# A change to a kernel

A Trainium2 kernel in Tile. Each change is traced through the code before it is run; then its result is given, and at the end why.

## The inputs

From the reference program:

~~~python
D_MODEL = 1024
BATCH = 1
SEQ = 1024
DEPTH = 1
DEC_BATCH = 8
DEC_SEQ = 4
PAST_LEN = 2048
PAGE_SIZE = 128
HEAD_DIM = 64
N_HEADS_ATTN = 8
N_HEADS_RWKV = 8
C_ATTN = N_HEADS_ATTN * HEAD_DIM
C_RWKV = N_HEADS_RWKV * HEAD_DIM
DILATIONS = ((128, 1), (512, 4), (2048, 16))
MAX_WINDOW = 2048
N_BUCKETS = 32
MAX_DISTANCE = 2048
LORA_DECAY = 32
LORA_ICLR = 32
LORA_GATE = 64
COLS_RWKV = 3 * C_RWKV + LORA_DECAY + LORA_ICLR + LORA_GATE
D_IN = 3 * C_ATTN + COLS_RWKV
PEER_HEADS = 8
PEER_KEYS = 128
PEER_EXPERTS = PEER_KEYS * PEER_KEYS
PEER_QDIM = 256
PEER_HALF = PEER_QDIM // 2
PEER_TOPK = 16
PEER_CHUNK = 256
NORM_EPS = 1e-6
GN_EPS = 64e-5
NEG_INF = -1e30
ATTN_SCALE = HEAD_DIM ** -0.5
kernel_name = 'hymba_dilated_rwkv7_peer_step'
~~~

The reference program's inputs, by name, type and shape:

~~~text
x_prompt: float32 [1, 1024, 1024]
x_sample: float32 [8, 4, 1024]
c_prompt: float32 [1, 1024]
c_sample: float32 [8, 1024]
cache_k_win: float32 [1, 8, 2048, 8, 64]
cache_v_win: float32 [1, 8, 2048, 8, 64]
state_wkv: float32 [1, 8, 8, 64, 64]
state_shift: float32 [1, 8, 1664]
ada_w: float32 [1, 1024, 6144]
ada_b: float32 [1, 6144]
norm1_g: float32 [1, 1024]
norm2_g: float32 [1, 1024]
w_in: float32 [1, 1024, 3200]
q_norm_g: float32 [1, 64]
k_norm_g: float32 [1, 64]
rel_bias: float32 [32, 8]
mu_shift: float32 [1, 1664]
w0: float32 [1, 512]
w_w2: float32 [1, 32, 512]
a0: float32 [1, 512]
w_a2: float32 [1, 32, 512]
w_g2: float32 [1, 64, 512]
k_k: float32 [1, 512]
k_a: float32 [1, 512]
r_k: float32 [1, 8, 64]
lnx_g: float32 [1, 512]
lnx_b: float32 [1, 512]
w_out: float32 [1, 1024, 1024]
w_peer_q: float32 [1, 1024, 2048]
peer_sub_keys: float32 [1, 8, 2, 128, 128]
expert_u: float32 [1, 16384, 1024]
expert_v: float32 [1, 16384, 1024]
~~~

## The kernel

This version passes the check below. Parts that the changes do not touch are left out, as marked.

~~~python
import itertools
import math
from contextlib import ExitStack
import numpy as np
import concourse.bass as bass
import concourse.tile as tile
from concourse import mybir
from concourse._compat import with_exitstack
FT = mybir.dt.float32
FR = mybir.dt.float32r
I32 = mybir.dt.int32
U32 = mybir.dt.uint32
AF = mybir.ActivationFunctionType
OP = mybir.AluOpType
AX = mybir.AxisListType
D = 1024
T = 1024
NS = 32
N = T + NS
NT = T // 128
KD = D // 128
H = 8
C = 64
WA = 512
CR = 1664
NCR = CR // 128
DIN = 3 * WA + CR
NQ = 2048
TOPK = 16
BIG = -1.0e30
FAR = 384
NEAR = 512
NKEY = FAR + NEAR
# ... lines 34 to 39 stand in the diff
POOL_LO = (1, 2, 3, 4, 5, 6, 7, 8, 9)
EARLY = 1
SPREAD = ("gp", "sc", "sc", "gp")
NCAND = sum(a * b for _, a, b in RECTS)
def _bucket(d):
    d = np.asarray(d, dtype=np.int64)
    safe = np.maximum(d, 1) / 16
    large = 16 + (np.log(safe) / math.log(2048 / 16) * 16).astype(np.int64)
    return np.where(d < 16, d, np.minimum(large, 31))
def _mult(d):
    d = np.asarray(d)
    m = ((d >= 0) & (d <= 128)).astype(np.int64)
    m += (d >= 0) & (d <= 512) & (d % 4 == 0)
    m += (d >= 0) & (d <= 2048) & (d % 16 == 0)
    return m
def _shape_constants():
# ... lines 56 to 73 left out
    out["iota128"] = np.repeat(np.arange(128, dtype=f)[None], 128, 0)
# ... lines 75 to 109 left out
def _ap(t, offset, ap):
    return bass.AP(tensor=t.tensor, offset=t.offset + offset, ap=ap)
class _Meter:
    def __init__(self):
        self.e = dict.fromkeys(("ve", "sc", "gp", "te", "dma"), 0.0)
# ... lines 115 to 121 left out
    def add(self, eng, op, out, args):
        n = 1
        for x in out.shape[1:]:
            n *= x
        if "dma" in op:
            gathered = op.startswith("indirect")
            if gathered:
                self.e["gp"] += 1040.0
            cost = 1456.0 if gathered else 100.0 + 4.0 * n * out.shape[0] / 360.0
            self.e["dma"] = max(self.e["dma"], self.t0) + cost
            if gathered:
                self.t = max(self.t, self.e["dma"])
            return
        if eng == "te":
            cost = n * 0.425 + 8 if args.dtype == FR else n * 1.67 + 5
        elif eng == "ve":
            cost = 60 + n * 1.04
        elif eng == "sc":
            cost = 180 + n * 0.8
        else:
            cost = 100 + n * 2.0
        if self.chained:
            end = max(self.e[eng], self.t) + cost
            self.t = end
        else:
            end = max(self.e[eng], self.t0) + cost
            self.t = max(self.t, end)
        self.e[eng] = end
# ... lines 150 to 166 left out
def tile_hybrid_step(ctx, tc, ins, outs):
    nc = tc.nc
    A = ins
    meter = _Meter()
    ve, sc, gp, te, sy = (_Metered(meter, n, e) for n, e in (("ve", nc.vector), ("sc", nc.scalar), ("gp", nc.gpsimd),
                                                               ("te", nc.tensor), ("sy", nc.sync)))
    def open_pool(es, name, side="left"):
        return es.enter_context(tc.tile_pool(name=name, bufs=1, side=side, reuse_waits="tile"))
    def open_psum(es, name, side="left", **tags):
        pool = es.enter_context(tc.tile_pool(name=name, bufs=1, space=bass.MemoryType.PSUM, side=side, reuse_waits="tile"))
# ... lines 177 to 179 left out
    const = open_pool(ctx, "const")
    dram = ctx.enter_context(tc.tile_pool(name="dram", bufs=1, space=bass.MemoryType.DRAM))
    def load(pool, name, shape=None, src=None):
        src = A["c_" + name] if src is None else src
# ... lines 184 to 186 left out
    def split(src, hi, lo, eng=None):
        sc.copy(hi, src)
        (eng or ve).tensor_tensor(lo, src, hi.bitcast(FT), op=OP.subtract)
    def piece(pool, src, kn, eng, bufs, wbufs):
        w = pool.tile([128, 1024], FT, tag="w", name="w", bufs=wbufs).rearrange("p (k c) -> p k c", k=kn)
        sy.dma_start(w, src)
        hl = [pool.tile([128, 1024], FR, tag=f"w{x}", name=f"w{x}", bufs=bufs).rearrange("p (k c) -> p k c", k=kn) for x in "hl"]
        split(w, *hl, eng=eng)
        return hl
    def mm3(out, l, r, first, last):
        if len(l) == 1:
            te.matmul(out, l[0], r[0], start=first, stop=last)
            return
        te.matmul(out, l[0], r[0], start=first, stop=False)
        te.matmul(out, l[0], r[1], start=False, stop=False)
        te.matmul(out, l[1], r[0], start=False, stop=last)
    ident = load(const, "ident")
    def rsqrt(pool, x, scale, bias, shape, name, floor=None):
# ... lines 205 to 207 left out
        if floor is None:
            ve.tensor_scalar(v, x, scale, bias, op0=OP.mult, op1=OP.add)
# ... lines 210 to 213 left out
        ve.tensor_tensor(z, y, y, op=OP.mult)
        ve.scalar_tensor_tensor(z, v, -0.5, z, op0=OP.mult, op1=OP.mult)
        ve.scalar_tensor_tensor(y, z, 1.5, y, op0=OP.add, op1=OP.mult)
        return y
    par = load(const, "par", src=A["par"])
# ... lines 219 to 221 left out
    def weave(*streams, fill=(), ahead=AHEAD):
        t0 = meter.t
        live = [[g, chained, t0, False] for g, chained in streams] + [[g, False, t0, True] for g in fill]
        while any(not s[3] for s in live):
            s = min(live, key=lambda s: s[2])
            meter.begin(s[2], s[1])
            try:
                if fill and not s[3]:
                    with tc.high_priority(offset=ahead):
                        next(s[0])
                else:
                    next(s[0])
                s[2] = meter.t
            except StopIteration:
                live.remove(s)
            meter.t = min((s[2] for s in live), default=meter.t)
            yield
        meter.t = max(meter.t, meter.busy())
# ... lines 240 to 242 left out
    mod_d = dram.tile([9, 6 * D], FT, name="mod_d")
    qkv_d = [dram.tile([NT + 1, 128, WA], FT, name=f"{x}_d") for x in "qkv"]
    pb_d = dram.tile([NCR, 128, N + 1], FT, name="pb_d")
    mix_d = dram.tile([KD, 128, N], FT, name="mix_d")
    x1_d = dram.tile([NT + 1, 128, D], FT, name="x1_d")
    h2_d = dram.tile([NT + 1, 128, D], FT, name="h2_d")
    wq_d = dram.tile([8, 128, KD, 256], FT, name="wq_d")
    bias_d = dram.tile([H, 1152], FT, name="bias_d")
    skew_d = dram.tile([H, 128, T], FT, name="skew_d")
    eids, gates = {}, {}
    def open_picked(es, name, tiles, ring=None):
        pa = open_pool(es, name)
        eid, gate = (_Ring(lambda i, x=x, dt=dt: pa.tile([128, 128], dt, tag=x, name=f"{x}{i}", bufs=ring or len(tiles)))
                     for x, dt in (("eid", I32), ("gate", FT)))
        for i in tiles:
            eids[i], gates[i] = eid, gate
# ... lines 259 to 262 left out
    def mod_rows(pool, seg, i, tag, n, bufs=1):
# ... lines 264 to 283 left out
    def ada_rows(pa, pp, scT, r, bufs):
        ps = pp("ada")
        for k in range(KD):
            for g in range(4):
                if g % 2 == 0:
                    w = pa.tile([128, 1024], FT, tag="adaw", name="adaw", bufs=bufs)
                    c0 = (4 * r + g) * 512
# ... lines 291 to 295 left out
        bias = pa.tile([128, 512], FT, tag="adab", name="adab", bufs=2)
        for g in range(4):
            c0 = (4 * r + g) * 512
            sy.dma_start(bias[32 * g:32 * g + 32, :], _ap(A["ada_b"], c0, [[0, 32], [1, 512]]))
        md = pa.tile([128, 512], FT, tag="md", name="md", bufs=2)
        ve.tensor_tensor(md, ps, bias, op=OP.add)
# ... lines 302 to 306 left out
        for g in range(4):
            c0 = (4 * r + g) * 512
# ... lines 309 to 323 left out
        sc.activation(out, pt, AF.Identity, scale=ab[:, 0, k, 0:1], bias=ab[:, 1, k, 0:1])
# ... lines 325 to 344 left out
    def norm_in(pa, pp, tiles, put):
# ... lines 346 to 356 left out
        c0 = NS if tiles[0] == NT else 0
        for k in range(KD):
# ... lines 359 to 362 left out
            hf = pa.tile([128, 512], FT, tag="hf", name="hf", bufs=2)
# ... lines 364 to 366 left out
    def project(pw, pp, hT, tiles, bufs=3, wbufs=2, rbufs=1, engs=(gp,)):
# ... lines 368 to 377 left out
        for ch in [12] + list(range(4, 8)) + list(range(0, 4)) + list(range(8, 12)):
# ... lines 379 to 393 left out
        for which in (1, 0, 2):
            for half in range(2):
                hc = slice(half * 256, half * 256 + 256)
                wp = [w_in(which * WA + half * 256, 4 * q, 4) for q in range(2)]
                row = pw.tile([128, nt, 256], FT, tag="row", name="row", bufs=rbufs)
# ... lines 399 to 466 left out
        ps = pp("rw")
# ... lines 468 to 474 left out
        ps = pp("rw")
# ... lines 476 to 507 left out
        ve.tensor_tensor(o, o, bv, op=OP.add)
        ve.tensor_tensor(o, o, g, op=OP.mult)
# ... lines 510 to 512 left out
    def rwkv_prompt(pp, side, qs):
        n = 256
        both = (0, 1)
        for qi in qs:
            t0 = 256 * qi
            with ExitStack() as es:
                pf = open_pool(es, "rwf", side)
# ... lines 520 to 608 left out
                with ExitStack() as e3:
# ... lines 610 to 630 left out
                    tv = pm.tile([128, 16, 32], FT, name="tv")
# ... lines 632 to 652 left out
                def chunk(j, gq, ych, py):
# ... lines 654 to 670 left out
                    for c in range(2):
                        cs = slice(64 * c, 64 * c + 64)
# ... lines 673 to 694 left out
                    px = pp("rw")
# ... lines 696 to 699 left out
                    px = pp("rw")
                    for h in range(4):
                        te.matmul(px[:, h * 128:(h + 1) * 128], R["BD"][:, j, 4 * gq + h], rt[:, h], start=True, stop=True)
                    x1 = T2("ar", 2)
                    sc.copy(x1, h4(px))
                    yield
                    px = pp("rw")
# ... lines 707 to 711 left out
                    px = pp("rw")
# ... lines 713 to 740 left out
                    for c in range(2):
                        s0, s1 = R["S"][c], R["S"][1 - c]
                        cs = slice(64 * c, 64 * c + 64)
# ... lines 744 to 779 left out
    def attn_bias(pa, pp):
# ... lines 781 to 797 left out
        for h in range(H):
# ... lines 799 to 801 left out
            for c in range(2):
                cs = slice(512 * c, 512 * c + 512)
# ... lines 804 to 808 left out
    def attn_prompt(pp, side, tiles, nb=None, pa=None, wide=False):
        with ExitStack() as es:
# ... lines 811 to 814 left out
            nb = nb or (3 if nkt < 4 else 2)
            live = {}
            def pair(p):
                ch = slice(p * 128, (p + 1) * 128)
# ... lines 819 to 837 left out
            def scores(p, j, h):
                vr, kT, qm, bt = live[p]
                nk = 128 * (tiles[j] + 1)
                st = pa.tile([128, L], FT, tag="st", name="st", bufs=nb)
                mx = pa.tile([128, 2], FT, tag="mx", name="mx", bufs=4)
                if h == 0:
                    live[p, j] = pa.tile([128, 2], FT, tag="rs", name="rs", bufs=4)
                npc = (nk + 511) // 512
                for c in range(npc):
                    k0, k1 = 512 * c, min(nk, 512 * c + 512)
                    ps = pp("at")
                    te.matmul(ps[:, :k1 - k0], qm[:, h, j * 128:(j + 1) * 128], kT[:, k0:k1], start=True, stop=True)
                    b0 = L - nk + k0
                    ve.tensor_tensor_reduce(out=st[:, k0:k1], in0=ps[:, :k1 - k0], in1=bt[:, h, b0:b0 + k1 - k0],
                                            scale=-1.0, scalar=3.0e38 if c == 0 else mx[:, 0:1],
                                            op0=OP.add, op1=OP.min, accum_out=mx[:, c:c + 1])
                sc.activation(st[:, :nk], st[:, :nk], AF.Exp, scale=-1.0, bias=mx[:, npc - 1:npc],
                              accum_out=live[p, j][:, h:h + 1])
                live[p, j, h] = st
# ... lines 857 to 905 left out
    def attn_sample(pp, side, pa=None):
        with ExitStack() as es:
# ... lines 908 to 917 left out
            HK = NKS // 2
# ... lines 919 to 938 left out
            for g in range(2):
# ... lines 940 to 946 left out
                for c in range(2):
                    cs = slice(c * HK, (c + 1) * HK)
# ... lines 949 to 993 left out
                for kb in range(0, 8, 2):
                    for b in range(4):
                        cols_b = slice(32 * b, 32 * b + 32)
                        m = min(2, 7 - kb)
                        vt = pa.tile([128, 2, WA], FT, tag="cvt", name="cvt", bufs=NCV)
                        sy.dma_start(vt[:, :m], A["vc"][4 * g + b, kb * 128:(kb + m) * 128, :].rearrange("(a p) c -> p a c", a=m))
# ... lines 1000 to 1013 left out
                ve.tensor_reduce(o2, om.rearrange("p (q e) c -> p (e c) q", e=2), axis=AX.X, op=OP.add)
# ... lines 1015 to 1026 left out
    samp_d = dram.tile([8, H, 4, 6, C], FT, name="samp_d")
    ys_d = dram.tile([8, H, 4, C], FT, name="ys_d")
    def rwkv_sample(pp, side):
        n = NS
        with ExitStack() as es:
            pf = open_pool(es, "rwsf", side)
            g, bv = (pf.tile([128, 4, NS], FT, name=x) for x in ("gs", "bvs"))
            e2 = ExitStack()
            pm = open_pool(e2, "rws", side)
            pv = pm.tile([128, NCR, 8, 4], FT, name="pv")
            raw = pm.tile([128, NCR, NS], FT, name="raws")
            shT = load(pm, "shT", src=A["shT"])
# ... lines 1039 to 1053 left out
            for p in range(4):
                sc.activation(sqk[:, p], xs[:, 4 + p], AF.Square, scale=P("kk", p))
            rn = key_norms(pm, pp, sqk, n, 1)
            yield
            for p in range(4):
                psl = slice(p * 128, (p + 1) * 128)
# ... lines 1060 to 1067 left out
                sc.activation(ta, ps[:, :n], AF.Tanh, scale=0.5, bias=R["half_a0"][:, p:p + 1])
# ... lines 1069 to 1082 left out
                for j, x in enumerate((kk, kka, k2, r)):
# ... lines 1084 to 1094 left out
            pm = open_pool(es, "rwss", side)
            st = pm.tile([128, 32, C], FT, name="st")
            sy.dma_start(st.rearrange("p a b -> p (a b)"), A["state"])
            vec = pm.tile([128, 4, 5, C], FT, tag="vec", name="vec", bufs=1)
            vv = pm.tile([128, 4, 32], FT, name="vv")
            for e in range(2):
                ps_ = slice(64 * e, 64 * e + 64)
                sy.dma_start(vec[ps_].rearrange("p t x c -> p t (x c)"), _ap(samp_d, 0, [[SX, 64], [6 * C, 4], [1, 5 * C]]))
                sy.dma_start(vv[ps_], _ap(samp_d, 5 * C + 32 * e, [[SX, 64], [6 * C, 4], [1, 32]]))
# ... lines 1104 to 1109 left out
            for t in range(4):
                ve.tensor_tensor(t1, st, bc(1, t), op=OP.mult)
                ve.tensor_reduce(sa, t1, axis=AX.X, op=OP.add, negate=True)
                gp.tensor_tensor(st, st, bc(0, t), op=OP.mult)
                yield
                gp.tensor_tensor(t1, sa[:, :, None].to_broadcast(full), bc(2, t), op=OP.mult)
                gp.tensor_tensor(st, st, t1, op=OP.add)
                yield
                gp.tensor_tensor(t1, vv[:, t, :, None].to_broadcast(full), bc(3, t), op=OP.mult)
                gp.tensor_tensor(st, st, t1, op=OP.add)
                yield
                ve.tensor_tensor(t1, st, bc(4, t), op=OP.mult)
                ve.tensor_reduce(yv[:, t], t1, axis=AX.X, op=OP.add)
# ... lines 1123 to 1132 left out
    def weights(pa, src, bufs=NW):
# ... lines 1134 to 1138 left out
    def shared_banks(pp, tiles):
        bk = [pp("mm") for _ in range((len(tiles) + 1) // 2)]
        return {i: (bk[j // 2][:, 256 * (j % 2):256 * (j % 2) + 256], j % 2 == 0) for j, i in enumerate(tiles)}
    def project_out(pa, pp, tiles, new_x1, new_h2, bufs=NW):
        ms, x1s = {}, {}
        for j, i in enumerate(tiles):
            n, c0 = rows(i), col0(i)
            ms[i] = pa.tile([128, KD, n], FT, tag=f"m{j}", name="m", bufs=1)
            sy.dma_start(ms[i], mix_d[:, :, c0:c0 + n].rearrange("k p t -> p k t"))
            x1s[i] = new_x1(i)
            sy.dma_start(x1s[i][:n], A["x"][NS + 128 * i:NS + 128 * i + 128, :] if i < NT else A["x"][:NS, :])
        yield
        for cq in range(4):
            s_ = slice(256 * cq, 256 * cq + 256)
            g1s = {}
            for i in tiles:
# ... lines 1155 to 1157 left out
                if i == NT:
                    for b in range(8):
                        sy.dma_start(g1[4 * b:4 * b + 4, :], _ap(mod_d, (1 + b) * 6 * D + 2 * D + 256 * cq, [[0, 4], [1, 256]]))
                else:
                    sy.dma_start(g1, _ap(mod_d, 2 * D + 256 * cq, [[0, 128], [1, 256]]))
# ... lines 1163 to 1165 left out
            for k, w in weights(pa, lambda k: _ap(A["w_out"], k * 128 * D + 256 * cq, [[D, 128], [128 * D, 2], [1, 256]]), bufs):
# ... lines 1167 to 1169 left out
            for i in tiles:
                n = rows(i)
                t = pa.tile([128, 256], FT, tag="tr", name="t", bufs=1)
# ... lines 1173 to 1175 left out
        for j, i in enumerate(tiles):
            n, x1 = rows(i), x1s[i]
# ... lines 1178 to 1180 left out
            t = pa.tile([128, D], FT, tag=tag, name="t2", bufs=1)
            sc.activation(t[:n], x1[:n], AF.Square, accum_out=ss[:n])
            sy.dma_start(x1_d[i, :n, :], x1[:n])
            rs = rsqrt(pa, ss, 1.0 / D, 1e-6, [128, 1], "n2r")
            t = pa.tile([128, D], FT, tag=tag, name="t2", bufs=1)
            sc.activation(t[:n], x1[:n], AF.Identity, scale=rs[:n])
            yield
            h2 = new_h2(i)
            while h2 is None:
                meter.t += 500.0
                yield
                h2 = new_h2(i)
            if i == NT:
                pt = pp("mm")
                for k in range(KD):
                    te.transpose(pt[:, k * n:(k + 1) * n], t[:n, k * 128:(k + 1) * 128], ident[:n, :n])
                scaled_sample(h2.rearrange("p k (b s) -> p k b s", s=4), pt[:, :KD * n], ab2)
            else:
                for q in range(2):
                    pt = pp("mm")
                    for k in range(4):
# ... lines 1202 to 1208 stand in the diff
                    for k in range(4):
                        te.transpose(pt[:n, k * 128:(k + 1) * 128], h2[:, 4 * q + k], ident)
                    sc.copy(t[:n, 512 * q:512 * q + 512], pt[:n])
                sy.dma_start(h2_d[i, :n, :], t[:n])
            yield
    def fold_keys(pa, pp, bufs):
        for hp_ in range(16):
            sk = pa.tile([128, 128], FT, tag="sk", name="sk", bufs=bufs)
            sy.dma_start(sk, A["skT"][:, hp_])
            w = pa.tile([128, D], FT, tag="wpT", name="wpT", bufs=bufs)
            sy.dma_start(w, A["wpT"][hp_])
            st = pa.tile([128, KD, 128], FT, tag="wst", name="wst", bufs=bufs)
            for q in range(2):
# ... lines 1222 to 1228 left out
    def route_scores(pa, pp, h2, tops, bufs=NW):
        whole = [i for i in h2 if i < NT]
        for g in range(8):
            ps = shared_banks(pp, whole)
            q = g % 4
            if NT in h2 and q == 0:
                quarters = pp("mm")
            for k, w in weights(pa, lambda k: wq_d[g, :, k:k + 2], bufs):
                for i in whole:
                    te.matmul(ps[i][0], h2[i][:, k], w, start=k == 0 and ps[i][1], stop=k == KD - 1, skip_group_check=True)
                if NT in h2:
                    te.matmul(quarters[NS * q:NS * q + NS, :256], h2[NT][:, k], w, start=k == 0, stop=k == KD - 1,
# ... lines 1241 to 1243 left out
            if NT in h2 and q == 3:
                best(pa, quarters, tops[0][NT], tops[1][NT], g // 4)
            yield
    def best(pa, ps, v, iu, g):
        r = pa.tile([128, 2, 128], FT, tag="tr", name="tr", bufs=1)
# ... lines 1249 to 1253 left out
        for x, sx, _ in two:
            ve.max_index(iu[:, x, :8], v[:, x, :8], sx)
        for x, _, rx in two:
            ve.max(v[:, x, 8:], rx)
        for x, _, rx in two:
            ve.max_index(iu[:, x, 8:], v[:, x, 8:], rx)
    def open_tops(es, name, tiles, side="left", ring=None):
        pa = open_pool(es, name, side)
        make = lambda x, dt: _Ring(lambda i: pa.tile([128, 16, TOPK], dt, tag=x, name=f"{x}{i}", bufs=ring or len(tiles)))
        return make("tv", FT), make("ti", U32)
    def open_pick(es, side="left"):
        pa = open_pool(es, "pick", side)
        return pa, load(pa, "place")
    def route_pick(pick, tops, i, eng=ve):
        pa, place = pick
        nh = H if i < NT else 2
        v, iu = (x[i][:, :2 * nh] for x in tops)
        eid, gate = (x[i][i][:, :TOPK * nh] for x in (eids, gates))
        fi = pa.tile([128, 16, TOPK], FT, tag="tf", name="tf", bufs=1)[:, :2 * nh]
        ve.tensor_copy(fi, iu)
        v4 = v.rearrange("p (h a) k -> p h a k", a=2)
        f4 = fi.rearrange("p (h a) k -> p h a k", a=2)
        ve.tensor_scalar(f4[:, :, 0], f4[:, :, 0], 128.0, None, op0=OP.mult)
        cand = pa.tile([128, TOPK, NCAND], FT, tag="tq", name="tc", bufs=2)[:, :nh]
        cid = pa.tile([128, H, NCAND], FT, tag="td", name="td", bufs=1)[:, :nh]
        o = 0
        for i0, ni, nj in RECTS:
            for x, y in ((cand, v4), (cid, f4)):
                ve.tensor_tensor(x[:, :, o:o + ni * nj].rearrange("p h (i j) -> p h i j", i=ni),
                                 y[:, :, 0, i0:i0 + ni, None].to_broadcast([128, nh, ni, nj]),
                                 y[:, :, 1, None, :nj].to_broadcast([128, nh, ni, nj]), op=OP.add)
            o += ni * nj
        code = cid.bitcast(I32)
        ve.tensor_tensor(code, cid, place[:, None, :].to_broadcast([128, nh, NCAND]), op=OP.add)
        top = pa.tile([128, H, TOPK], FT, tag="tt", name="tt", bufs=1)[:, :nh]
        pu = pa.tile([128, H, TOPK], U32, tag="tp", name="tp", bufs=1)[:, :nh]
        r = pa.tile([128, TOPK, NCAND], FT, tag="tq", name="ts", bufs=2)[:, :nh]
        for h in range(nh):
            ve.max(top[:, h, :8], cand[:, h])
        for h in range(nh):
            ve.match_replace(r[:, h], top[:, h, :8], cand[:, h], -3.0e38)
        for h in range(nh):
            ve.max_index(pu[:, h, :8], top[:, h, :8], cand[:, h])
        for h in range(nh):
            ve.max(top[:, h, 8:], r[:, h])
        for h in range(nh):
            ve.max_index(pu[:, h, 8:], top[:, h, 8:], r[:, h])
        yield
        pf = pa.tile([128, H, TOPK], I32, tag="te", name="te", bufs=1)[:, :nh]
        ve.tensor_scalar(pf, pu.bitcast(I32), 14, None, op0=OP.logical_shift_left)
        sh = [128, TOPK, NCAND]
        eqs = []
        for h in range(nh + 1):
            if h < nh:
                eq = pa.tile(sh, I32, tag="tq", name="tq", bufs=2)
                eqs.append(eq)
                eng.tensor_tensor(eq, code[:, h, None, :].to_broadcast(sh), pf[:, h, :, None].to_broadcast(sh), op=OP.subtract)
            if h:
                ve.tensor_reduce(eid[:, TOPK * (h - 1):TOPK * h], eqs[h - 1].bitcast(U32), axis=AX.X, op=OP.min)
                yield
        gs = pa.tile([128, H], FT, tag="th", name="th", bufs=1)[:, :nh]
        gv = gate.rearrange("p (h k) -> p h k", h=nh)
        ve.tensor_tensor(gv, top, top[:, :, :1].to_broadcast([128, nh, TOPK]), op=OP.subtract)
        sc.activation(gate, gate, AF.Exp)
        ve.tensor_reduce(gs, gv, axis=AX.X, op=OP.add)
        ve.reciprocal(gs, gs)
        ve.tensor_tensor(gv, gv, gs[:, :, None].to_broadcast([128, nh, TOPK]), op=OP.mult)
        yield
    def gathered(gat, table, idx):
        t = gat.tile([128, D], FT, tag="row", name="row", bufs=NROW)
        gp.indirect_dma_start(out=t, out_offset=None, in_=table,
                              in_offset=bass.IndirectOffsetOnAxis(ap=idx, axis=0))
        return t
    def expert_dots(gat, pg, eid, gate, h2, npick):
        hp2 = pg("gh", D)
        sc.copy(hp2, h2)
        co = gat.tile([128, 128], FT, tag="co", name="co", bufs=2)
        dots[eid.tensor.name] = co
        for j in range(npick):
            t = gathered(gat, A["expert_u"], eid[:, j:j + 1])
            ve.tensor_tensor_reduce(out=t, in0=t, in1=hp2, scale=1.0, scalar=0.0, op0=OP.mult, op1=OP.add,
                                    accum_out=co[:, j:j + 1])
            yield
# ... lines 1337 to 1342 stand in the diff
        g2 = mod_rows(pool, 5, i, "row", n, NROW)
        ve.tensor_tensor(g2[:n], acc[:n], g2[:n], op=OP.mult)
        ve.tensor_tensor(x1[:n], x1[:n], g2[:n], op=OP.add)
        if i < NT:
            sy.dma_start(outs["y_p"][128 * i:128 * (i + 1), :], x1)
        else:
            sy.dma_start(outs["y_s"], x1[:n])
    def gather_u(gat, pg, i):
        h2 = gat.tile([128, D], FT, tag="row", name="h2", bufs=NROW)
        sy.dma_start(h2, h2_d[i])
        yield from expert_dots(gat, pg, eids[i][i], gates[i][i], h2, 128)
    def sum_rows(gat, acc, co, eid, npick):
        for j in range(npick):
            t = gathered(gat, A["expert_v"], eid[:, j:j + 1])
            if j == 0:
                ve.tensor_scalar(acc, t, co[:, 0:1], None, op0=OP.mult)
            else:
                ve.scalar_tensor_tensor(acc, t, co[:, j:j + 1], acc, op0=OP.mult, op1=OP.add)
            yield
    def gather_v(gat, acc_bank, i):
        eid = eids[i][i]
        acc = acc_bank()
        yield from sum_rows(gat, acc, dots[eid.tensor.name], eid, 128)
        finish(gat, acc, i, 128)
        yield
    def gather_sample(gat, pg, acc_bank):
        eid, gate = eids[NT][NT], gates[NT][NT]
        h2 = gat.tile([128, D], FT, tag="row", name="h2", bufs=NROW)
        for q in range(4):
            sy.dma_start(h2[NS * q:NS * q + NS], h2_d[NT, :NS, :])
        yield from expert_dots(gat, pg, eid, gate, h2, 32)
        acc = acc_bank()
        yield from sum_rows(gat, acc, dots[eid.tensor.name], eid, 32)
        part = gat.tile([128, D], FT, tag="row", name="part", bufs=NROW)
        sc.copy(part, acc)
        qsel = load(gat, "qsel")
        tot = acc_bank()
        for hf in range(2):
            te.matmul(tot[:NS, 512 * hf:512 * hf + 512], qsel, part[:, 512 * hf:512 * hf + 512], start=True, stop=True)
        finish(gat, tot, NT, NS)
        yield
    NDENSE = 640
# ... lines 1385 to 1391 stand in the diff
        ve.tensor_copy(kf, keys)
        pt = pp("sp")
        for x, src in enumerate((kf[:, 0], kf[:, 1], gts)):
            te.transpose(pt[:, x * 128:(x + 1) * 128], src, ident)
        tr = pa.tile([128, 3, 128], FT, tag="tr3", name="tr3", bufs=1)
        sc.copy(tr, pt[:, :384].rearrange("p (x t) -> p x t", x=3))
        neg = pa.tile([128, 2, 128], FT, tag="kf", name="neg", bufs=1)
        nk, ng = neg[:, 0], neg[:, 1]
        gp.tensor_scalar(nk, tr[:, 0], -1.0, None, op0=OP.mult)
        gp.tensor_scalar(ng, tr[:, 2], -1.0, None, op0=OP.mult)
        last = stage = None
        def out():
            nonlocal stage
            if last:
                t4, ps = last
                if t4 % 8 == 0:
                    stage = stages[0]() if len(stages) > 1 and t4 % 16 else stages[-1]()
                t = 4 * t4 % 32
                sc.copy(stage[:, :, t:t + 4], ps.rearrange("p (t i) -> p i t", t=4))
                if t == 28:
                    sy.dma_start(g_d[(c0 + 4 * t4) // 32], stage)
        for t4 in range(32):
            ps = pp("sp")
            sh = [128, 2, 128]
            for x in range(2):
                a = pa.tile(sh, FT, tag="oha", name="oha", bufs=3)
                b = pa.tile(sh, FT, tag="ohb", name="ohb", bufs=3)
                o = 4 * t4 + 2 * x
                ve.tensor_tensor(b, iota128[:, None, :].to_broadcast(sh), tr[:, 1, o:o + 2, None].to_broadcast(sh),
                                 op=OP.is_equal)
                for j in range(2):
                    t = slice(o + j, o + j + 1)
                    e = SPREAD[2 * x + j]
                    if e == "sc":
                        sc.activation(a[:, j], iota128, AF.Abs, bias=nk[:, t])
                        sc.activation(a[:, j], a[:, j], AF.Relu, scale=ng[:, t], bias=tr[:, 2, t])
                    else:
                        (ve if e == "ve" else gp).tensor_scalar(a[:, j], iota128, tr[:, 0, t], tr[:, 2, t],
                                                                op0=OP.is_equal, op1=OP.mult)
                if x == 0:
                    out()
                for j in range(2):
                    y = 2 * x + j
                    te.matmul(ps[:, y * 128:(y + 1) * 128], b[:, j], a[:, j], start=True, stop=True)
            last = t4, ps
            yield
        out()
    def split2(src, hi, lo, j):
        sc.copy(hi, src)
        (gp if j in POOL_LO else ve).tensor_tensor(lo, src, hi.bitcast(FT), op=OP.subtract)
    def dense(pa, pp, acc, h2T, tiles):
        nt = len(tiles)
        n = 128 * nt
        NG = 4
        C_, V_, G_ = {}, {}, {}
        gate2 = {}
        def hidden(b):
            uh = pa.tile([128, KD, 128], FR, tag="uh", name="uh", bufs=2)
            ul = pa.tile([128, KD, 128], FR, tag="ul", name="ul", bufs=2)
            for x in range(2):
                ks = slice(4 * x, 4 * x + 4)
                u = pa.tile([128, 4, 128], FT, tag="u", name="u", bufs=3)
                sy.dma_start(u, A["uT"][b, :, ks])
# ... lines 1455 to 1473 stand in the diff
                v = pa.tile([128, 512], FT, tag="v", name="v", bufs=2)
                sy.dma_start(v, A["expert_v"][128 * b:128 * b + 128, 512 * dh:512 * dh + 512])
                vh = pa.tile([128, 512], FR, tag="vh", name="vh", bufs=5)
                vl = pa.tile([128, 512], FR, tag="vl", name="vl", bufs=5)
                split2(v, vh, vl, b % 8)
                V_[b, dh] = (vh, vl)
        def output(grp, dh, tt):
            ps = pp("d")
            for x in range(NG):
                b = NG * grp + x
                mm3(ps, [c[:, 128 * tt:128 * tt + 128] for c in C_[b]], V_[b, dh], x == 0, x == NG - 1)
            if grp == 0:
                ve.tensor_copy(acc[:, tt, dh], ps)
            else:
                ve.tensor_tensor(acc[:, tt, dh], acc[:, tt, dh], ps, op=OP.add)
            if grp < ngrp - 1:
                return
            i, cs = tiles[tt], slice(512 * dh, 512 * dh + 512)
            if tt == 0:
                gate2[dh] = pa.tile([128, 512], FT, tag="act", name="g2", bufs=2)
                sy.dma_start(gate2[dh], _ap(mod_d, 5 * D + 512 * dh, [[0, 128], [1, 512]]))
            x1 = pa.tile([128, 512], FT, tag="u", name="fx", bufs=3)
            sy.dma_start(x1, x1_d[i, :, cs])
            ve.tensor_tensor(acc[:, tt, dh], acc[:, tt, dh], gate2[dh], op=OP.mult)
            ve.tensor_tensor(x1, x1, acc[:, tt, dh], op=OP.add)
            sy.dma_start(outs["y_p"][128 * i:128 * (i + 1), cs], x1)
# ... lines 1500 to 1522 left out
    def operands(pool, name, tiles):
        n = columns(tiles)[-1][1] + 128
        return [pool.tile([128, KD, n], FR, name=f"{name}{s}") for s in range(2)]
    n3 = 256
    hT3_d = dram.tile([128, KD, n3], FT, name="hT3_d")
    def into(hT):
        def put(k, cs, x):
            split(x, hT[0][:, k, cs], hT[1][:, k, cs])
        return put
    def into_dram(k, cs, x):
        sy.dma_start(hT3_d[:, k, cs], x)
    es = ExitStack()
    h2_ = ExitStack()
    hp2 = open_pool(h2_, "h_2")
    hT2 = operands(hp2, "hT2", set_2)
    hp1 = open_pool(es, "h_1")
    hT1 = operands(hp1, "hT1", set_1)
    with es:
        pn = open_pool(es, "norm1", "right")
        pa = open_pool(es, "ada", "right")
        pw = open_pool(es, "proj1")
        pp = open_psum(es, "proj1p", pj=2, ada=1, tr=2, fb=2)
# ... lines 1545 to 1552 left out
        rest = chain(norm_in(pn, pp, set_2, into(hT2)), norm_in(pn, pp, set_3, into_dram))
        bias = attn_bias(open_pool(es, "pbias", "right"), pp)
        next(bias)
        run(weave((project(pw, pp, hT1, columns(set_1), 4, 3, 2, (ve, gp)), False), (chain(rest, bias), False)))
    first.close()
    er = ExitStack()
    rc = open_pool(er, "rconst", "right")
    sample_consts(rc)
    delta_consts(rc)
    with ExitStack() as es:
        pw = open_pool(es, "proj2")
        pp = open_psum(es, "proj2p", pj=2, rw=3, py=1, rs=2)
        rs = lambda tag: pp("rs")
        def late():
            yield from attn_prompt(rs, "left", [0, 1])
            with ExitStack() as e2:
                pa = open_pool(e2, "ada2")
                scT = conditioning(pa)
                yield from ada_rows(pa, rs, scT, 1, 2)
        run(weave((project(pw, pp, hT2, columns(set_2), 4, 2, 1), False), (rwkv_prompt(pp, "right", (0,)), True),
                  (late(), False)))
    h2_.close()
    with ExitStack() as es:
        pw = open_pool(es, "proj3")
        hT3 = operands(pw, "hT3", set_3)
        pp = open_psum(es, "proj3p", pj=2, rw=3, py=1, ada=1, fk=1)
        pa = open_pool(es, "ada2")
        scT = conditioning(pa)
        for k in range(KD):
            hf = pw.tile([128, n3], FT, tag="h3", name="h3", bufs=2)
            sy.dma_start(hf, hT3_d[:, k])
# ... lines 1584 to 1605 stand in the diff
        tops = open_tops(es, "tops_A", dense_set, ring=2)
        pick = open_pick(es)
        def delta():
            yield from rwkv_prompt(pp, "right", (2,))
            ready.add("q2")
            yield from rwkv_prompt(pp, "right", (3,))
            ready.add("q3")
        pf = open_pool(es, "front")
        ea = ExitStack()
        pa_ = open_pool(ea, "attn_A")
        h2A = {}
# ... lines 1617 to 1627 stand in the diff
                if i > 3:
                    yield from until("q2")
                yield from project_out(pf, p_fr, [i], new_x1, new_h2)
                if i in hcol:
                    sy.dma_start(h2_f[:, :, hcol[i]:hcol[i] + 128], h2A[i])
                ready.add(("h2", i))
        def scores():
            for i in dense_set + [5]:
                yield from until(("h2", i))
                if i > 1:
                    yield from until(i - 2)
                yield from route_scores(pf, p_fr, {i: h2A[i]}, tops)
# ... lines 1640 to 1659 stand in the diff
        with ExitStack() as e2:
            other = open_psum(e2, "otherp", at=2, rs=1)
            px = lambda tag: other("at")
            def last():
                yield from att
                ea.close()
# ... lines 1666 to 1680 stand in the diff
        for k in range(KD):
            split(hf[:, k], h2T[0][:, k], h2T[1][:, k])
    pd = open_psum(ctx, "densep", d=4)
    all_experts = dense(pa, pd, acc, h2T, dense_set)
    def routed(pp, tiles, side):
        with ExitStack() as e2:
            h2s = open_pool(e2, "h2_B", side)
            x1 = {i: h2s.tile([128, D], FT, name=f"x1B{i}") for i in tiles}
            h2 = {i: x1[i][:, :KD * rows(i)].rearrange("p (k t) -> p k t", k=KD) for i in tiles}
            with ExitStack() as e3:
                yield from project_out(open_pool(e3, "frontB", side), pp, tiles, x1.get, h2.get, 2)
            tops = open_tops(e2, "tops_B", tiles, side)
            with ExitStack() as e3:
                yield from route_scores(open_pool(e3, "routeB", side), pp, h2, tops, 5)
            pick = open_pick(e2, side)
            for i in tiles:
                yield from route_pick(pick, tops, i, gp)
                ready.add(i)
    pg = open_psum(ctx, "gatp", gh=1)
    gat = open_pool(ctx, "gat", "right")
    bank_g = lambda: pg("gh", D)
    bank_a = lambda: banks("ga", D)
    def gather_all():
        yield from gather_u(gat, pg, 5)
        yield from gather_v(gat, bank_g, 5)
        yield from until(NT)
        yield from gather_sample(gat, pg, bank_g)
        yield from until("all")
        yield from gather_u(gat, pg, 6)
        yield from weave((gather_v(gat, bank_a, 6), False), (gather_u(gat, pg, 7), False))
        yield from gather_v(gat, bank_g, 7)
    some = gather_all()
    with ExitStack() as es:
        pp = open_psum(es, "backp2", at=2)
        p_at = lambda tag: pp("at")
        run(weave((routed(p_at, [6, 7, NT], "right"), True), fill=[some, all_experts]))
    ready.add("all")
    banks = open_psum(ctx, "gatp2", ga=1)
    run(weave((some, False), fill=[all_experts]))
    run(all_experts)
def _layout(i):
# ... lines 1722 to 1724 left out
    a["x"] = np.concatenate([g["x_sample"].reshape(NS, D), g["x_prompt"][0]], 0)
# ... lines 1726 to 1738 left out
    a["wpT"] = g["w_peer_q"][0].reshape(D, 16, 128).transpose(1, 2, 0)
    a["skT"] = g["peer_sub_keys"][0].reshape(16, 128, 128).transpose(2, 0, 1)
    a["expert_u"] = g["expert_u"][0]
    a["uT"] = g["expert_u"][0].reshape(128, 128, KD, 128).transpose(0, 3, 2, 1)
# ... lines 1743 to 1759 left out
_OUTS = {
    "k_p": (T, WA), "v_p": (T, WA), "k_s": (NS, WA), "v_s": (NS, WA), "sh_p": (1, CR), "sh_s": (8, CR),
    "wkv_p": (H, C, C), "wkv_s": (128, 2048),
    "y_p": (T, D), "y_s": (NS, D),
}
def kernel(**inputs):
    from concourse import bacc
    from concourse.bass_utils import run_bass_kernel_spmd
# ... lines 1768 to 1777 left out
    return (o["y_p"].reshape(1, T, D), o["y_s"].reshape(8, 4, D),
# ... lines 1779 to 1782 left out
~~~

## The check

Each version is built for the chip and then run in the instruction-level simulator with its race detector on. The run must end, and the outputs must be finite and agree with the reference within bounds. A version can fail by a data race, a semaphore race, a deadlock, NaN or inf, wrong values, a read of memory that it has not written, or a refusal by the build. The simulator fills memory that was never written with NaN and refuses most reads of bytes that still belong to an earlier tile. Tile gives a tile its slot at its first write; tiles of one tag take their slots in the order in which the code first writes them, while other ready work may be reordered; a deadlock over slots is found when the kernel is built.

## Change 1, to the kernel above

~~~diff
--- before.py
+++ after.py
@@ -34,6 +34,7 @@
 NKS = NKEY + NS
 RECTS = ((0, 1, 16), (1, 1, 8), (2, 1, 5), (3, 1, 4), (4, 1, 3), (5, 3, 2), (8, 8, 1))
 NROW = 5
+NEARLY = 2
 NW = 3
 NCV = 3
 AHEAD = 3000
@@ -1202,7 +1203,7 @@
                         te.transpose(pt[:, k * 128:(k + 1) * 128], t[:, (4 * q + k) * 128:(4 * q + k + 1) * 128], ident)
                     for k in range(4):
                         scaled(h2[:, 4 * q + k], pt[:, k * 128:(k + 1) * 128], 4 * q + k, ab2)
-            if i not in dense_set:
+            if i not in hidden_set:
                 t = pa.tile([128, D], FT, tag=tag, name="t2", bufs=1)
                 for q in range(2):
                     pt = pp("mm")
@@ -1337,6 +1338,21 @@
         sc.activation(co[:, :npick], co[:, :npick], AF.Gelu)
         ve.tensor_tensor(co[:, :npick], co[:, :npick], gate[:, :npick], op=OP.mult)
     dots = {}
+    def early_dots(gat, i):
+        eid, gate = eids[i][i], gates[i][i]
+        h2 = gat.tile([128, D], FT, name="h2e")
+        sy.dma_start(h2, h2_d[i])
+        co = gat.tile([128, 128], FT, name="coe")
+        for j in range(128):
+            t = gat.tile([128, D], FT, tag="row", name="row", bufs=NEARLY)
+            gp.indirect_dma_start(out=t, out_offset=None, in_=A["expert_u"],
+                                  in_offset=bass.IndirectOffsetOnAxis(ap=eid[:, j:j + 1], axis=0))
+            ve.tensor_tensor_reduce(out=t, in0=t, in1=h2, scale=1.0, scalar=0.0, op0=OP.mult, op1=OP.add,
+                                    accum_out=co[:, j:j + 1])
+            yield
+        sc.activation(co, co, AF.Gelu)
+        ve.tensor_tensor(gate, co, gate, op=OP.mult)
+        yield
     def finish(pool, acc, i, n):
         x1 = pool.tile([128, D], FT, tag="row", name="fx", bufs=NROW)
         sy.dma_start(x1[:n], x1_d[i, :n, :])
@@ -1385,7 +1401,7 @@
     g_d = dram.tile([NDENSE // 32, 128, 128, 32], FT, name="g_d")
     def spread_gates(pa, pp, i, c0, iota128, stages):
         eid, gts = eids[i][i], gates[i][i]
-        keys = pa.tile([128, 2, 128], I32, tag="keys", name="keys", bufs=1)
+        keys = pa.tile([128, 2, 128], FT, tag="ohb", name="keys", bufs=3).bitcast(I32)
         ve.tensor_scalar(keys[:, 0], eid, 7, None, op0=OP.arith_shift_right)
         ve.tensor_scalar(keys[:, 1], eid, 127, None, op0=OP.bitwise_and)
         kf = pa.tile([128, 2, 128], FT, tag="kf", name="kf", bufs=1)
@@ -1455,19 +1471,17 @@
                 split2(u, uh[:, ks], ul[:, ks], 8 + b % 2)
             ch = pa.tile([128, n], FR, tag="ch", name="ch", bufs=NG + EARLY)
             cl = pa.tile([128, n], FR, tag="cl", name="cl", bufs=NG + EARLY)
-            for h in range(2):
-                if b % 4 == 0:
-                    G_[h] = pa.tile([128, n // 64, 4, 32], FT, tag="g", name="g", bufs=3)
-                    sy.dma_start(G_[h], g_d[n // 64 * h:n // 64 * (h + 1), :, b:b + 4].rearrange("s e i t -> e s i t"))
-                cs = slice(h * n // 2, (h + 1) * n // 2)
-                ps = pp("d")
-                for k in range(KD):
-                    mm3(ps[:, :n // 2], (uh[:, k], ul[:, k]), [x[:, k, cs] for x in h2T], k == 0, k == KD - 1)
-                t = ps[:, :n // 2]
-                sc.activation(t, t, AF.Gelu)
-                tv = t.rearrange("p (s t) -> p s t", t=32)
-                ve.tensor_tensor(tv, tv, G_[h][:, :, b % 4], op=OP.mult)
-                split(t, ch[:, cs], cl[:, cs])
+            if b % 4 == 0:
+                G_[0] = pa.tile([128, n // 32, 4, 32], FT, tag="g", name="g", bufs=2)
+                sy.dma_start(G_[0], g_d[:, :, b:b + 4].rearrange("s e i t -> e s i t"))
+            ps = pp("d")
+            for k in range(KD):
+                mm3(ps, (uh[:, k], ul[:, k]), [x[:, k] for x in h2T], k == 0, k == KD - 1)
+            sc.activation(ps, ps, AF.Gelu)
+            v = lambda x: x.rearrange("p (s t) -> p s t", t=32)
+            ve.tensor_tensor(v(ps), v(ps), G_[0][:, 4:, b % 4], op=OP.mult)
+            split(ps, ch[:, 128:], cl[:, 128:])
+            split(G_[0][:, :4, b % 4], v(ch)[:, :4], v(cl)[:, :4])
             C_[b] = (ch, cl)
         def values(grp, dh):
             for b in range(NG * grp, NG * grp + NG):
@@ -1584,22 +1598,25 @@
             split(hf, hT3[0][:, k], hT3[1][:, k])
         run(weave((project(pw, pp, hT3, columns(set_3), 2, 2, 1, (gp, ve)), False), (rwkv_prompt(pp, "right", (1,)), True),
                   (chain(ada_rows(pa, pp, scT, 2, 4), fold_keys(pa, pp, 2)), False)))
-    dense_set = [0, 1, 2, 3, 4]
+    dense_set, hidden_set = [0, 1, 2, 3, 4], [1, 2, 3, 4]
+    NHID = 128 * len(hidden_set)
     ready = set()
     def until(x):
         while x not in ready:
             meter.t += 500.0
             yield
     open_picked(ctx, "picked_5", [5])
-    h2_f = dram.tile([128, KD, NDENSE], FT, name="h2_f")
-    hcol = {i: 128 * i for i in dense_set}
+    h2_f = dram.tile([128, KD, NHID], FT, name="h2_f")
+    hcol = {i: 128 * j for j, i in enumerate(hidden_set)}
     with ExitStack() as es:
         ps4 = open_psum(es, "frontp", at=3, sp=2)
         p_at = lambda tag: ps4(tag if tag == "sp" else "at")
         p_fr = lambda tag: ps4("at")
         ed = ExitStack()
         pp = open_psum(ed, "deltap", rw=2, py=1)
-        open_picked(es, "picked_A", dense_set, 2)
+        open_picked(es, "picked_0", [0])
+        open_picked(es, "picked_A", hidden_set, 2)
+        gat0 = open_pool(es, "gat0")
         ps_ = open_pool(es, "spread")
         iota = load(ps_, "iota128")
         stages = [lambda: ps_.tile([128, 128, 32], FT, tag="stage", name="stage", bufs=1)]
@@ -1617,11 +1634,11 @@
         def new_h2(i):
             if i in h2A:
                 return h2A[i]
-            if len(h2A) < 2 or ("scores", max(h2A) - 1) in ready:
+            if not h2A or ("scores", max(h2A)) in ready:
                 h2A[i] = pf.tile([128, KD, 128], FT, tag="h2A", name="h2A", bufs=2)
                 return h2A[i]
         def new_x1(i):
-            return pf.tile([128, D], FT, tag="x1", name="x1", bufs=1)
+            return pf.tile([128, D], FT, tag="h2A", name="x1", bufs=2)
         def front():
             for i in dense_set + [5]:
                 yield from until(("mix", i))
@@ -1640,20 +1657,26 @@
                 ready.add(("scores", i))
         def attention():
             for tiles in ([2, 3], [4], [5]):
-                yield from attn_prompt(p_at, "left", tiles, pa=pa_)
+                if tiles == [5]:
+                    yield from until("q3")
+                yield from attn_prompt(p_at, "left", tiles, nb=1 if tiles == [4] else None, pa=pa_)
                 ready.update(("mix", i) for i in tiles)
         def picks():
             for i in dense_set + [5]:
                 yield from until(("scores", i))
                 yield from route_pick(pick, tops, i, gp)
                 ready.add(i)
+        def early():
+            yield from until(0)
+            yield from early_dots(gat0, 0)
+            ready.add("acts")
         def spreads():
-            for i in dense_set:
-                yield from until(i)
+            for i in [1, 2, 3, 0, 4]:
+                yield from until(i if i else "acts")
                 yield from spread_gates(ps_, p_at, i, 128 * i, iota, stages)
         ready.update((("mix", 0), ("mix", 1)))
         att = attention()
-        streams = [front(), scores(), picks(), spreads()]
+        streams = [front(), scores(), picks(), spreads(), early()]
         run(weave((delta(), True), fill=streams + [att]))
         ed.close()
         er.close()
@@ -1666,15 +1689,15 @@
                 yield from attn_prompt(px, "left", [6, 7], wide=True)
             sample_consts(open_pool(e2, "sconst", "right"))
             pc = open_pool(e2, "atts", "right")
-            rest = weave(*((g, c) for g, c in zip(streams, (True, True, False, False))), (last(), True))
+            rest = weave(*((g, c) for g, c in zip(streams, (True, True, False, False, False))), (last(), True))
             run(weave((rwkv_sample(lambda tag: other("rs"), "right"), True), (attn_sample(lambda tag: other("rs"), "right", pc), True), fill=[rest]))
             run(rest)
     open_picked(ctx, "picked", [NT, 6, 7])
     hpd = open_pool(ctx, "h2T", "right")
-    h2T = [hpd.tile([128, KD, NDENSE], FR, name=f"h2T{s}") for s in range(2)]
+    h2T = [hpd.tile([128, KD, NHID], FR, name=f"h2T{s}") for s in range(2)]
     pa = open_pool(ctx, "dense")
     acc = pa.tile([128, len(dense_set), 2, 512], FT, name="dacc")
-    hf = acc.rearrange("p a b c -> p (a b c)").rearrange("p (k t) -> p k t", k=KD)
+    hf = acc[:, :len(hidden_set)].rearrange("p a b c -> p (a b c)").rearrange("p (k t) -> p k t", k=KD)
     with tc.high_priority(offset=AHEAD):
         for k in range(KD):
             sy.dma_start(hf[:, k], h2_f[:, k])
~~~

### Trace

1. Hunks in order:
 - `NEARLY = 2` is a new buffer count.
 - `project_out` stores `h2_d` for tiles outside `hidden_set`, so tile 0 is now stored too.
 - `early_dots` is new: pool `gat0`, tags `h2e`, `coe`, `row` with 2 buffers. It overwrites `gates[0][0]`.
 - `keys` moves into tag `ohb`, 3 buffers.
 - `hidden` uses one 512-column bank, one `G_[0]` of 20 slabs, and copies tile 0's slabs straight into `ch`/`cl`.
 - `hidden_set`, `NHID = 512`, `h2_f` and `hcol` shrink.
 - Pools `picked_0` and `gat0` are new.
 - `x1` shares tag `h2A` (2 buffers) with h2, under a new condition in `new_h2`.
 - Attention [5] waits for `q3`, and [4] gets `nb=1`.
 - Spread order becomes 1, 2, 3, 0, 4, tile 0 waiting for "acts"; there is a fifth stream.
 - `h2T` and `hf` are narrowed.

2. `h2_d` for tile 0: who writes it before `sy.dma_start(h2, h2_d[i])`? `project_out` writes `h2_d[i, :n, :]` where `i not in hidden_set`, and 0 is not in [1, 2, 3, 4]. `early` starts after `ready.add(0)`, which follows the scores of tile 0 and hence `("h2", 0)`. The store is traced first and n = 128, so the whole slab is written.

3. `early_dots` operands. Each gather writes a [128,1024] fp32 row indexed by a [128,1] int32 column. VectorE multiplies `t` by `h2`, both in SBUF, and accumulates into `co[:, j]`. Trips j = 0, 1 take the two `row` slots; j = 2 waits for the reduce of j = 0, which depends on nothing later; j = 127 fills the last column. All 128 columns of `co` are written before Gelu. Then `gate` of tile 0 becomes gelu(dot) times the softmax gate. Its sign is that of the dot, no longer always positive. That is a new fact for any reader of `gates[0][0]`.

4. `keys` in `ohb`: [128,2,128] fp32 has the byte size of an `ohb` tile. It is written as int32 by two VectorE ops, then read once by `ve.tensor_copy(kf, keys)`. Later `b` tiles are first written after it, and its release waits only for that copy. Slots 0, 1, 2 turn over with no cycle.

5. The shared tag `h2A`: can x1 and h2 lock each other out? Both are 4096 bytes per partition. Tile 0: x1 takes slot A, h2 slot B (`not h2A`). x1(0) is last read by the normalising activation. x1(1) then takes A. `new_h2(1)` returns None until `("scores", 0)` is ready, so every reader of h2(0) is already traced when h2(1) is made, and it takes B. Tile 2 repeats this with scores 1. Scores(2) waits for pick 0 and pick 0 for scores 0 only, so the chain has no loop. The last, tile 5, waits for scores 4, which waits for pick 2. This closes.

6. Rings of ids and gates. `picked_A` has 2 slots over tiles 1 to 4. Pick 3 needs spread 1's reads of its ids and gates finished, pick 4 those of spread 2. The spread order puts 1 and 2 ahead of 0, which waits for the gathers; tile 0 has its own pool. Spread 0 waits for "acts", which needs only tile 0. No cycle appears.

7. Attention. `until("q3")` is set by `delta`, which is a non-fill stream and does not wait for attention. With `nb=1`, one `st` serves tile 4: nk = 640 gives npc = 2, so the next head may hold two of three `at` banks while the previous head's `st` is consumed through the third. The consuming lines are left out, so this is a small open risk. Space cannot be totalled: `gat0` adds 12.5 KiB and `picked_0` 1 KiB, while x1 (4 KiB), `keys` (1 KiB) and at least one `st` change in the other direction.

8. The hidden layer. `mm3(ps, …)` streams 512 columns into [128,512] fp32, exactly 2048 bytes, one bank, as the Trainium skill's PSUM page allows. `h2T` is [128,8,512]. `G_[0]` is [128,20,4,32]; `[:, 4:, b % 4]` is [128,16,32] = 512 elements and matches `v(ps)`. `ch[:, 128:]` of 640 columns is 512 wide, and `v(ch)[:, :4]` is 128 wide. Each VectorE op has at most one PSUM input. Trip b = 0 loads slabs for i = 0..3, b = 124 for 124..127. `hcol[1] = 0`, so hidden columns 0..511 are tiles 1..4, agreeing with slabs 4..19. `hf` views 4·1024 = 8·512 elements. Shapes hold.

9. Is the straight copy of tile 0 the right quantity? `split(G_[0][:, :4, …], …)` takes g_d as finished coefficients. The spread is a one-hot product summed over picks, so gelu·gate is linear in it and duplicates add properly, provided the one-hot scaling is right for any sign of the coefficient.

10. That proviso against `SPREAD = ("gp", "sc", "sc", "gp")`. For "gp": `op0=OP.is_equal, op1=OP.mult` gives g at the key and 0 elsewhere, any sign. For "sc": `AF.Abs, bias=nk` gives |i − key|, then `AF.Relu, scale=ng[:, t], bias=tr[:, 2, t]` with ng = −g gives relu(g − g·|i − key|). With g = 0.05: distance 0 gives 0.05, distance 1 gives 0, distance 2 relu(−0.05) = 0. With g = −0.01: distance 0 gives relu(−0.01) = 0, distance 1 gives 0, distance 2 gives 0.01, distance 100 gives 0.99. The wanted −0.01 is lost, and nearly every other key gets a positive number up to about a hundred times larger.

11. Does that reach an output? At t4 = 0, x = 0, j = 1 and x = 1, j = 0 are "sc": tokens 1 and 2. The same holds at t4 = 16 (tokens 65, 66) and t4 = 31 (125, 126), so half the tokens of tile 0. Gelu of a negative dot is negative and softmax gates are positive, so a large share of 128 picks per token is negative. The matmul with `b` puts these ramps in g_d slabs 0..3, `split` puts them in `ch`, `output` multiplies them by expert values, and `outs["y_p"]` rows 0..127 receive them. Nothing between `ve.tensor_tensor(gate, co, gate, …)` and the spread restores the sign. Tiles 1..4 still spread positive gates and are unaffected. The numbers stay finite.

12. Ordering of g_d: the write of slabs 0..3 precedes the dense reads in trace, and the DRAM tile's dependencies are tracked. No race is seen.

13. Weighing: the sign failure in step 10 happens on every schedule and gives finite wrong rows in `y_p`. The earlier-met alternatives, a build refusal for space or a slot cycle from `nb=1`, are only possible and rest on unprinted lines. The forecast is wrong values, from the ScalarE Relu form fed with negative coefficients of tile 0.

Verdict before the run: it gives wrong values (chance of passing: 4 in 100).

### Result

The version was refused by the build.

~~~text
AssertionError: In a pool, same tags must have the same bufs, align_bytes and offset, but bufs 1 != 2 or align_bytes 32 != 32 or offset None != None for st
  line 234, in weave: next(s[0])
  line 1662, in attention: yield from attn_prompt(p_at, "left", tiles, nb=1 if tiles == [4] else None, pa=pa_)
  line 899, in attn_prompt: scores(p, j, h)
  line 842, in scores: st = pa.tile([128, L], FT, tag="st", name="st", bufs=nb)
~~~

## Trying a fix

The message compares tag `st` within one pool: `bufs 1 != 2`. The alignments agree (32 and 32) and both offsets are None. `attention` passes the same `pa_` for [2, 3], [4] and [5], so all three calls share one tag. The call for [2, 3] leaves `nb` unset; four key tiles, likely `nkt`, give 2. The call for [4] then asks for 1. The line with `nb=1 if tiles == [4] else None` set it off. While all three calls share the tag in `pa_`, they need one count; the default 2 is what the passing kernel used and keeps two heads in flight. Step 10 separately finds that the ScalarE form loses negative coefficients. Only tile 0 has them, so here its one-hots are to take the `is_equal`, `mult` form, which keeps any sign.

~~~diff
--- before.py
+++ after.py
@@ -1439,5 +1439,5 @@
                     t = slice(o + j, o + j + 1)
                     e = SPREAD[2 * x + j]
-                    if e == "sc":
+                    if e == "sc" and i > 0:
                         sc.activation(a[:, j], iota128, AF.Abs, bias=nk[:, t])
                         sc.activation(a[:, j], a[:, j], AF.Relu, scale=ng[:, t], bias=tr[:, 2, t])
@@ -1660,5 +1660,5 @@
                 if tiles == [5]:
                     yield from until("q3")
-                yield from attn_prompt(p_at, "left", tiles, nb=1 if tiles == [4] else None, pa=pa_)
+                yield from attn_prompt(p_at, "left", tiles, pa=pa_)
                 ready.update(("mix", i) for i in tiles)
         def picks():
~~~

All calls into `pa_` now agree on the count, and tile 0 spreads signed coefficients through GpSimd, so both known faults close. The remaining risk is space: `gat0` adds 12.5 KiB and `picked_0` 1 KiB, while `x1` and `keys` return 5 KiB, a net 8.5 KiB per partition beside left-out pools. A refusal for space is the main danger; a slot cycle in tag `h2A` looks unlikely, since each h2 waits for the previous scores. Chance of passing: 57 in 100.

The patched version was refused by the build.

~~~text
ValueError: Not enough space for pool "rwm2" with 36.3125 kb per partition, max_allocated=0 in MemoryType.SB. There was 31.71875 kb per partition left
  Pool allocated at kernel.py:175
  line 1797, in kernel: tile_hybrid_step(tc, ia, oa)
~~~

### A second try, on top of the first

The run shows the `st` count conflict is gone; a space fault that it hid now appears. Pool "rwm2" needs 36.3125 KiB and finds 31.71875, so 4.59375 KiB per partition are missing. The change holds `gat0` (`h2e` 4, `coe` 0.5, two `row` tiles 8) and `picked_0` (1) open beside the prompt's delta stream, 13.5 KiB in all, while the shared `x1` and `keys` give back 5. A repair must free at least 4.6 KiB without dropping a tile. One `row` slot gives 4, since each gather only needs the previous reduce finished. Two slots instead of three for `oha` and `ohb` give 1 each, and each pair is consumed by its own matmuls. `NW` of 2 likely gives 2 more, a count `project_out` already gets in `routed`.

~~~diff
--- before.py
+++ after.py
@@ -35,6 +35,6 @@
 RECTS = ((0, 1, 16), (1, 1, 8), (2, 1, 5), (3, 1, 4), (4, 1, 3), (5, 3, 2), (8, 8, 1))
 NROW = 5
-NEARLY = 2
-NW = 3
+NEARLY = 1
+NW = 2
 NCV = 3
 AHEAD = 3000
@@ -1402,5 +1402,5 @@
     def spread_gates(pa, pp, i, c0, iota128, stages):
         eid, gts = eids[i][i], gates[i][i]
-        keys = pa.tile([128, 2, 128], FT, tag="ohb", name="keys", bufs=3).bitcast(I32)
+        keys = pa.tile([128, 2, 128], FT, tag="ohb", name="keys", bufs=2).bitcast(I32)
         ve.tensor_scalar(keys[:, 0], eid, 7, None, op0=OP.arith_shift_right)
         ve.tensor_scalar(keys[:, 1], eid, 127, None, op0=OP.bitwise_and)
@@ -1431,6 +1431,6 @@
             sh = [128, 2, 128]
             for x in range(2):
-                a = pa.tile(sh, FT, tag="oha", name="oha", bufs=3)
-                b = pa.tile(sh, FT, tag="ohb", name="ohb", bufs=3)
+                a = pa.tile(sh, FT, tag="oha", name="oha", bufs=2)
+                b = pa.tile(sh, FT, tag="ohb", name="ohb", bufs=2)
                 o = 4 * t4 + 2 * x
                 ve.tensor_tensor(b, iota128[:, None, :].to_broadcast(sh), tr[:, 1, o:o + 2, None].to_broadcast(sh),
~~~

The three certain savings total 6 KiB against 4.59375 missing, so "rwm2" should fit, and `NW` likely adds margin. With fewer slots, each next first write waits for readers that stand before it in the code, so no slot cycle is expected. What remains is a later pool with less room, or a second hidden fault in the tile 0 path, whose values have not yet been run. A pass is somewhat more likely than not. Chance of passing: 62 in 100.

The patched version passed the check.

The build accepts the patched version and the check passes it, values included (not run on a chip). It cures the faults, but `early_dots` gives up the overlap of a gather with the reduce before it. No run tested the `NW` or sign hunks alone; the first rests on left-out lines, as does the reading of `nkt`. "each h2 waits for the previous scores" is false for the first: `not h2A` lets it through.

## Why change 1 failed

By the build's rule, a tag has one buffer count, one alignment and one offset per pool, whichever call makes the tile. Before the change, the calls on `pa_` passed no `nb`, so one default served them all.

The space fault behind it follows a second rule: pools open together must fit in a partition at once. The change added a net 8.5 KiB by the printed tiles. Less the 4.59375 KiB missing, that puts the baseline's room at "rwm2" at about 3.9 KiB, a figure inferred and not printed.

The sign fault of steps 10 and 11 was never run unpatched. Its rule is that relu(g − g·|i − key|) is a scaled one-hot only for g that is not negative. Positive softmax gates protected that form before `early_dots` overwrote tile 0's gates.

On a chip. The build refuses this version, so no program exists and nothing reaches a chip.

The trace in hindsight. Step 7 treated `nb=1` as a question of live `st` tiles and `at` banks, and never compared it with the earlier call on the same `pa_`. The default `nb = nb or (3 if nkt < 4 else 2)` yields only 3 or 2, so 1 disagrees with either before any run. For the same reason no `st` slot could be counted as space saved. Its note that space could not be totalled was sound, and the shortage proved real once the count was mended.

Step 13 weighed a refusal as merely possible and forecast wrong values, but a build refusal comes before any value is computed. Steps 10 and 11 hold in arithmetic; the factor is distance minus one, so at most 126.

To carry over. When a change passes a buffer count for one call only, list every call that makes the same tag in the same pool object and compare the counts before weighing slots or values. Then add up what the change holds open beside the largest other pools.
